# A change to a kernel

A Trainium2 kernel in Tile. Each change is traced through the code before it is run; then its result is given, and at the end why.

## The inputs

From the reference program:

~~~python
D_MODEL = 1024
BATCH = 1
SEQ = 1024
DEPTH = 1
EXPAND = 2
D_MIX = EXPAND * D_MODEL
RET_WIDTH = D_MIX // 2
MLA_WIDTH = D_MIX - RET_WIDTH
RET_V_DIM = 128
RET_QK_DIM = 64
RET_HEADS = RET_WIDTH // RET_V_DIM
MLA_V = 128
MLA_NOPE = 64
MLA_ROPE = 32
MLA_HEADS = MLA_WIDTH // MLA_V
Q_LORA = 384
KV_LORA = 256
CHUNK = 128
Q_BLOCK = 128
ROPE_BASE = 10000.0
EPS = 1e-6
SPLIT_SIZES = (
    RET_HEADS * RET_QK_DIM,
    RET_HEADS * RET_QK_DIM,
    RET_WIDTH,
    RET_WIDTH,
    Q_LORA,
    KV_LORA,
    MLA_ROPE,
    MLA_WIDTH,
)
D_IN = sum(SPLIT_SIZES)
kernel_name = "hybrid_retention_mla_block"
_drawn_inputs = setup_inputs
def setup_inputs(seed: int = 0) -> dict:
    key = jax.random.key(seed)
    ks = jax.random.split(key, 24)
    f32 = jnp.float32
    def nrm(k, shape, scale):
        return jax.random.normal(k, shape, f32) * scale
    def gain(k, shape):
        return 1.0 + 0.02 * jax.random.normal(k, shape, f32)
    x = jax.random.normal(ks[0], (BATCH, SEQ, D_MODEL), f32)
    c = jax.random.normal(ks[1], (BATCH, D_MODEL), f32)
    offsets = jax.random.randint(ks[2], (BATCH, 1), 0, 4096, dtype=jnp.int32)
    positions = jnp.arange(SEQ, dtype=jnp.int32)[None, :] + offsets
    heads = np.arange(RET_HEADS, dtype=np.float32)
    base_logit = jnp.asarray(np.log(2.0 ** (5.0 + heads) - 1.0), f32)
    return {
        "x": x,
        "c": c,
        "positions": positions,
        "norm_w": gain(ks[3], (D_MODEL,)),
        "w_ada": nrm(ks[4], (D_MODEL, 3 * D_MODEL), 0.2 * D_MODEL ** -0.5),
        "b_ada": nrm(ks[5], (3 * D_MODEL,), 0.02),
        "w_in": nrm(ks[6], (D_MODEL, D_IN), D_MODEL ** -0.5),
        "ret_decay_logit_fwd": base_logit + 0.1 * jax.random.normal(ks[7], (RET_HEADS,), f32),
        "ret_decay_logit_bwd": base_logit + 0.1 * jax.random.normal(ks[8], (RET_HEADS,), f32),
        "ret_gn_w": gain(ks[9], (RET_HEADS, RET_V_DIM)),
        "q_norm_w": gain(ks[10], (Q_LORA,)),
        "w_uq": nrm(ks[11], (Q_LORA, MLA_HEADS * (MLA_NOPE + MLA_ROPE)), Q_LORA ** -0.5),
        "kv_norm_w": gain(ks[12], (KV_LORA,)),
        "w_ukv": nrm(ks[13], (KV_LORA, MLA_HEADS * (MLA_NOPE + MLA_V)), KV_LORA ** -0.5),
        "qn_nope_w": gain(ks[14], (MLA_NOPE,)),
        "qn_rope_w": gain(ks[15], (MLA_ROPE,)),
        "kn_nope_w": gain(ks[16], (MLA_NOPE,)),
        "kn_rope_w": gain(ks[17], (MLA_ROPE,)),
        "mla_out_norm_w": gain(ks[18], (MLA_WIDTH,)),
        "w_out": nrm(ks[19], (D_MIX, D_MODEL), D_MIX ** -0.5),
    }
def setup_inputs(seed=0):
    import zlib
    import numpy as np
    out = dict(_drawn_inputs(seed))
    spreads = {}
    factors = {'norm_w': 8.0,
     'b_ada': 3.923,
     'ret_gn_w': 8.0,
     'q_norm_w': 8.0,
     'kv_norm_w': 8.0,
     'qn_nope_w': 8.0,
     'qn_rope_w': 8.0,
     'kn_nope_w': 8.0,
     'kn_rope_w': 8.0,
     'mla_out_norm_w': 8.0}
    for name, (base, spread) in spreads.items():
        noise = np.random.default_rng([zlib.crc32(name.encode()), seed]).standard_normal(out[name].shape)
        drawn = base * np.exp(spread * noise) if base else spread * noise
        out[name] = __import__('jax').numpy.asarray(drawn.astype(out[name].dtype))
    for name, factor in factors.items():
        out[name] = (out[name] * factor).astype(out[name].dtype)
    return out
~~~

## The kernel

This version passes the check below. Parts that the changes do not touch are left out, as marked.

~~~python
from contextlib import ExitStack
import numpy as np
import concourse.bass as bass
import concourse.tile as tile
from concourse import mybir
from concourse.masks import make_identity
F32 = mybir.dt.float32
F32R = mybir.dt.float32r
I32 = mybir.dt.int32
AF = mybir.ActivationFunctionType
ALU = mybir.AluOpType
AX = mybir.AxisListType
PSUM = bass.MemoryType.PSUM
DRAM = bass.MemoryType.DRAM
P = 128
D = 1024
S = 1024
KT = D // P
NT = S // P
H = 8
QL = 384
KL = 256
EPS = 1e-6
MAGIC = 12582912.0
def body(tc, I, O):
    nc = tc.nc
    V, A, G, T, SY = nc.vector, nc.scalar, nc.gpsimd, nc.tensor, nc.sync
    top = ExitStack()
    const = top.enter_context(tc.tile_pool(name="const", bufs=1))
    dram = top.enter_context(tc.tile_pool(name="dram", bufs=1, space=DRAM))
    def ctile(name, cols, dt=F32):
        return const.tile([P, cols], dt, name=name, tag=name)
    sm_in = ctile("small", SMALL_N)
    SY.dma_start(out=sm_in, in_=I["small"])
    pos_i = ctile("pos", NT, I32)
    A.dma_start(out=pos_i, in_=I["pos"])
# ... lines 37 to 39 left out
    ident = ctile("ident", P)
    make_identity(nc, ident)
    ones = ctile("ones", 1)
    V.memset(ones, 1.0)
    neghalf = ctile("neghalf", 24)
# ... lines 45 to 47 left out
    def rstd(out, ms, n):
        e = const.tile([P, 24], F32, name="rs_e", tag="rs_e", bufs=3)
        G.tensor_tensor(out=e[:, :n], in0=ms, in1=epst[:, :n], op=ALU.add)
        G.tensor_tensor(out=out, in0=e[:, :n], in1=neghalf[:, :n], op=ALU.pow)
    def mm3(out, lh, ll, rh, rl, first, last, **kw):
        T.matmul(out, lh, rh, start=first, stop=False, **kw)
        T.matmul(out, lh, rl, start=False, stop=False, **kw)
        T.matmul(out, ll, rh, start=False, stop=last, **kw)
# ... lines 56 to 58 left out
    p_h = s_h.enter_context(tc.tile_pool(name="ph", bufs=1, side="left"))
    p_ring = s_ring.enter_context(tc.tile_pool(name="ring", bufs=7, side="right"))
    def split(raw, shape, tag_h="wh", tag_l="wl", pool=None):
        pool = pool or p_ring
        n = raw.shape[1]
        hi = pool.tile([P, n], F32R, name=tag_h, tag=tag_h)
        lo = pool.tile([P, n], F32R, name=tag_l, tag=tag_l)
        A.copy(out=hi, in_=raw)
        G.tensor_tensor(out=lo, in0=raw, in1=hi, op=ALU.subtract)
        return hi.rearrange(*shape[0], **shape[1]), lo.rearrange(*shape[0], **shape[1])
    def wpage(src, n, k):
        raw = p_ring.tile([P, n], F32, name="wr", tag="wr", bufs=2)
        SY.dma_start(out=raw, in_=src)
        return split(raw, (("p (k n) -> p k n",), {"k": k}))
    ps1 = ExitStack()
    pp = ps1.enter_context(tc.tile_pool(name="ps1", bufs=1, space=PSUM))
    def acc(n=512):
        return pp.tile([P, n], F32, name="acc", tag="acc", bufs=5)
    def sm(n=512):
        return pp.tile([P, n], F32, name="sm", tag="sm", bufs=3)
    hh = [p_h.tile([P, S], F32R, name=f"hh{k}", tag=f"hh{k}") for k in range(KT)]
    hl = [p_h.tile([P, S], F32R, name=f"hl{k}", tag=f"hl{k}") for k in range(KT)]
    modg = ctile("modg", KT)
    s_w = [None] * KT
    ts_ = lambda t: slice(t * P, (t + 1) * P)
    rts = ExitStack()
    p_rc = rts.enter_context(tc.tile_pool(name="rc", bufs=1, side="left"))
    st = ExitStack()
    p_st = st.enter_context(tc.tile_pool(name="start", bufs=1, side="left"))
    p_sc = p_st
    xk = []
    for k in range(KT):
        x_ = p_st.tile([P, S], F32, name=f"x{k}", tag=f"x{k}")
        SY.dma_start(out=x_, in_=I["xT"][k])
        xk.append(x_)
    lg = ctile("lg", 16)
    lt = [ctile(f"lt{i}", 16) for i in range(5)]
    V.scalar_tensor_tensor(out=lt[0], in0=lgt, scalar=-1.0, in1=lgt, op0=ALU.mult, op1=ALU.max)
    A.activation(lt[1], lt[0], AF.Exp, scale=-1.0)
    V.tensor_scalar(out=lt[2], in0=lt[1], scalar1=2.0, scalar2=None, op0=ALU.add)
    V.reciprocal(out=lt[2], in_=lt[2])
    V.tensor_tensor(out=lt[1], in0=lt[1], in1=lt[2], op=ALU.mult)
    V.tensor_tensor(out=lt[2], in0=lt[1], in1=lt[1], op=ALU.mult)
    V.memset(lt[3], 1.0 / 17.0)
    for m in (15, 13, 11, 9, 7, 5, 3, 1):
        V.tensor_tensor(out=lt[3], in0=lt[3], in1=lt[2], op=ALU.mult)
        V.tensor_scalar(out=lt[3], in0=lt[3], scalar1=1.0 / m, scalar2=None, op0=ALU.add)
    V.tensor_tensor(out=lt[3], in0=lt[3], in1=lt[1], op=ALU.mult)
    V.tensor_scalar(out=lt[4], in0=lgt, scalar1=0.0, scalar2=None, op0=ALU.min)
    V.scalar_tensor_tensor(out=lg, in0=lt[3], scalar=-2.0, in1=lt[4], op0=ALU.mult, op1=ALU.add)
    lgs = ctile("lgs", H)
    V.tensor_copy(out=lgs[0:64], in_=lg[0:64, 0:8])
    V.tensor_copy(out=lgs[64:128], in_=lg[64:128, 8:16])
    gch = ctile("gch", H)
    A.activation(gch, lgs, AF.Exp, scale=128.0)
    kfac = const.tile([P, H, 2], F32, name="kfac", tag="kfac")
    A.activation(kfac[:, :, 0], lg[:, 0:8], AF.Exp, scale=rowc[:, 0:1])
    A.activation(kfac[:, :, 1], lg[:, 8:16], AF.Exp, scale=rowc[:, 1:2])
    V.tensor_scalar(out=kfac, in0=kfac, scalar1=0.125, scalar2=None, op0=ALU.mult)
    qfac = p_rc.tile([P, H, P], F32, name="qfac", tag="qfac")
    mask = p_rc.tile([P, H, P], F32, name="mask", tag="mask")
    for h in range(H):
        A.activation(qfac[:, h], rel[:, 2], AF.Exp, scale=lgs[:, h:h + 1])
        mt = p_st.tile([P, P], F32, name="mt", tag="mt", bufs=2)
        m2 = p_st.tile([P, P], F32, name="m2", tag="m2", bufs=2)
        G.tensor_scalar(out=mt, in0=rel[:, 1], scalar1=lg[:, 8 + h:9 + h], scalar2=0.0, op0=ALU.mult, op1=ALU.add)
        G.tensor_scalar(out=m2, in0=rel[:, 0], scalar1=lg[:, h:h + 1], scalar2=0.0, op0=ALU.mult, op1=ALU.add)
        G.tensor_tensor(out=mt, in0=mt, in1=m2, op=ALU.add)
        A.activation(mask[:, h], mt, AF.Exp)
    V.tensor_scalar(out=mask, in0=mask, scalar1=0.125, scalar2=None, op0=ALU.mult)
    sc_col = ctile("sc_col", KT)
    A.activation(sc_col, c_sb, AF.Silu)
    sc = p_sc.tile([P, D], F32, name="sc", tag="sc")
    def bcast_row(dst, r):
        for half in range(2):
            ps = sm()
            for q in range(4):
                t = half * 4 + q
                T.matmul(ps[:, ts_(q)], r[:, t:t + 1].broadcast_to([P, P]), ident, start=True, stop=True)
            A.copy(out=dst[:, half * 512:(half + 1) * 512], in_=ps)
    bcast_row(sc, sc_col)
    sacc = p_st.tile([P, S], F32, name="sacc", tag="rB")
    A.activation(sacc, xk[0], AF.Square)
    for k in range(1, KT):
        sq = p_st.tile([P, S], F32, name="sq", tag="wa", bufs=5)
        A.activation(sq, xk[k], AF.Square)
        V.tensor_tensor(out=sacc, in0=sacc, in1=sq, op=ALU.add)
    ssq = sm(NT)
    for t in range(NT):
        T.matmul(ssq[:, t:t + 1], sacc[:, ts_(t)], ones, start=True, stop=True)
    msq = ctile("msq", NT)
    V.tensor_scalar(out=msq, in0=ssq[:, 0:NT], scalar1=1.0 / D, scalar2=EPS, op0=ALU.mult, op1=ALU.add)
    r_x = ctile("r_x", NT)
    G.tensor_tensor(out=r_x, in0=msq, in1=neghalf[:, :NT], op=ALU.pow)
    rB = p_st.tile([P, S], F32, name="rB", tag="rB")
    bcast_row(rB, r_x)
    def wa_tile(f, pool, bufs):
        wa = pool.tile([P, D], F32, name="wa", tag="wa", bufs=bufs)
        SY.dma_start(out=wa, in_=I["w_ada"][f])
        return wa
    w0 = []
    acc0 = [acc() for _ in range(5)]
    for k in range(KT):
        wa_s = wa_tile(KT + k, p_st, 5)
        wa_b = wa_tile(k, p_st, 5)
        mp = p_st.tile([P, 2], F32, name="mp", tag="mp", bufs=2)
        V.scalar_tensor_tensor(out=wa_s, in0=wa_s, scalar=1.0, in1=sc, op0=ALU.mult, op1=ALU.mult,
                               accum_out=mp[:, 0:1])
        G.tensor_tensor(out=wa_b, in0=wa_b, in1=sc, op=ALU.mult)
        A.activation(wa_b, wa_b, AF.Copy, accum_out=mp[:, 1:2])
        b1 = p_st.tile([P, 3], F32, name="b1", tag="b1", bufs=2)
        V.tensor_scalar(out=b1[:, 0:1], in0=mp[:, 0:1], scalar1=bada[:, KT + k:KT + k + 1], scalar2=1.0,
                        op0=ALU.add, op1=ALU.add)
        V.tensor_tensor(out=b1[:, 1:2], in0=b1[:, 0:1], in1=nw[:, k:k + 1], op=ALU.mult)
        V.tensor_tensor(out=b1[:, 2:3], in0=mp[:, 1:2], in1=bada[:, k:k + 1], op=ALU.add)
        t_ = xk[k]
        V.scalar_tensor_tensor(out=t_, in0=xk[k], scalar=b1[:, 1:2], in1=rB, op0=ALU.mult, op1=ALU.mult)
        A.activation(hh[k], t_, AF.Identity, bias=b1[:, 2:3], scale=1.0)
        V.scalar_tensor_tensor(out=hl[k], in0=t_, scalar=b1[:, 2:3], in1=hh[k], op0=ALU.add, op1=ALU.subtract)
        if k % 2 == 0:
            w0.append(wpage(I["w_ret"][0][k // 2], 1024, 2))
        wh, wl = w0[k // 2]
        for t in range(5):
            mm3(acc0[t], hh[k][:, ts_(t)], hl[k][:, ts_(t)], wh[:, k % 2], wl[:, k % 2], k == 0, k == KT - 1)
    Cr = const.tile([P, NT, 32], F32, name="Cr", tag="Cr")
    Sr = const.tile([P, NT, 32], F32, name="Sr", tag="Sr")
    posf = ctile("posf", NT)
    V.tensor_copy(out=posf, in_=pos_i)
    rtmp = p_st.tile([P, 4, NT, 32], F32, name="rtmp", tag="wa", bufs=5)
    ang, nn, nh, yy = (rtmp[:, j] for j in range(4))
    for t in range(NT):
        V.tensor_scalar(out=ang[:, t], in0=invf, scalar1=posf[:, t:t + 1], scalar2=None, op0=ALU.mult)
    def rnd(out, in_, scale, magic):
        V.tensor_scalar(out=out, in0=in_, scalar1=scale, scalar2=magic, op0=ALU.mult, op1=ALU.add)
        V.tensor_scalar(out=out, in0=out, scalar1=-magic, scalar2=None, op0=ALU.add)
    def axpy(n, cst):
        V.scalar_tensor_tensor(out=yy, in0=n, scalar=-cst, in1=yy, op0=ALU.mult, op1=ALU.add)
    rnd(nn, ang, float(np.float32(1 / (2 * np.pi))), MAGIC)
    rnd(nh, nn, 1.0, MAGIC * 4096.0)
    V.tensor_tensor(out=nn, in0=nn, in1=nh, op=ALU.subtract)
# ... lines 199 to 204 left out
    V.tensor_copy(out=yy, in_=ang)
# ... lines 206 to 212 left out
    V.tensor_scalar(out=yy, in0=yy, scalar1=PI_IN, scalar2=-PI_IN, op0=ALU.min, op1=ALU.max)
    A.activation(Sr, yy, AF.Sin)
    V.scalar_tensor_tensor(out=nn, in0=yy, scalar=-1.0, in1=yy, op0=ALU.mult, op1=ALU.max)
    V.tensor_scalar(out=nn, in0=nn, scalar1=-1.0, scalar2=HALF_PI, op0=ALU.mult, op1=ALU.add)
    A.activation(Cr, nn, AF.Sin)
    st.close()
    p_ret = rts.enter_context(tc.tile_pool(name="ret", bufs=1, side="left"))
    retD = dram.tile([H, P, S], F32, name="retD")
    mgD = dram.tile([H, P, S], F32, name="mgD")
    rbuf = [p_ret.tile([P, 8, 64], F32, name=f"rb{i}", tag=f"rb{i}") for i in range(2)]
    for b_ in rbuf:
        G.memset(b_, 0.0)
    for g in range(4):
        w = w0 if g == 0 else [wpage(I["w_ret"][g][j], 1024, 2) for j in range(4)]
        vv = []
        ST = p_ret.tile([P, NT, 2, P], F32, name="ST", tag="ST")
        sT = [None] * NT
        qdT = [None] * NT
        for t in range(NT):
            if g == 0 and t < 5:
                ps = acc0[t]
            else:
                ps = acc()
                for k in range(KT):
                    wh, wl = w[k // 2]
                    mm3(ps, hh[k][:, ts_(t)], hl[k][:, ts_(t)], wh[:, k % 2], wl[:, k % 2], k == 0, k == KT - 1)
            v_ = p_ret.tile([P, 2, P], F32, name="v", tag="v", bufs=9)
# ... lines 240 to 242 left out
            t1 = p_ret.tile([P, 4, 2, 32], F32, name="t1", tag="t1", bufs=2)
            t2 = p_ret.tile([P, 4, 2, 32], F32, name="t2", tag="t2", bufs=2)
# ... lines 245 to 253 left out
            kd = p_ret.tile([P, 2, 2, 64], F32, name="kd", tag="kd", bufs=2)
# ... lines 255 to 261 left out
            qkT_ = p_ret.tile([P, 4, P], F32, name="qkT", tag="qkT", bufs=2)
            A.copy(out=qkT_.rearrange("p a b -> p (a b)"), in_=tp)
            qdT_ = p_ret.tile([P, 2, P], F32, name="qdT", tag="qdT", bufs=8)
# ... lines 265 to 269 left out
            sT_ = p_ret.tile([P, 2, P], F32, name="sT", tag="sT", bufs=8)
# ... lines 271 to 293 left out
        sg = p_ret.tile([P, 2, S], F32, name="sg", tag="sg")
# ... lines 295 to 303 left out
        for half in range(2):
            mv = p_ret.tile([P, 4, 2, 2], F32, name="mv", tag="mv", bufs=2)
            ob = []
            for q in range(4):
# ... lines 308 to 313 left out
                o_ = p_ret.tile([P, 2, P], F32, name="o", tag="o", bufs=5)
                A.copy(out=o_.rearrange("p h d -> p (h d)"), in_=op)
                for h in range(2):
                    bs = p_ret.tile([P, 6], F32, name="bs", tag="bs", bufs=4)
# ... lines 318 to 320 left out
            rst = p_ret.tile([P, 4, 2], F32, name="rst", tag="rst", bufs=2)
# ... lines 322 to 326 left out
            for h in range(2):
# ... lines 328 to 330 left out
                ro = p_ret.tile([P, 512], F32, name="ro", tag="ro", bufs=2)
# ... lines 332 to 338 left out
    p_lat = s_lat.enter_context(tc.tile_pool(name="lat", bufs=1, side="right"))
    lw = ExitStack()
    p_lw = lw.enter_context(tc.tile_pool(name="latw", bufs=1, side="right"))
    cqh = [p_lat.tile([P, S], F32R, name=f"cqh{j}", tag=f"cqh{j}") for j in range(3)]
    cql = [p_lat.tile([P, S], F32R, name=f"cql{j}", tag=f"cql{j}") for j in range(3)]
    ckh = [p_lat.tile([P, S], F32R, name=f"ckh{j}", tag=f"ckh{j}") for j in range(2)]
    ckl = [p_lat.tile([P, S], F32R, name=f"ckl{j}", tag=f"ckl{j}") for j in range(2)]
    mtab = {}
    for i, (nm, tab) in enumerate((("Cq", Cr), ("Sq", Sr), ("Ck", Cr), ("Sk", Sr))):
        m = p_lat.tile([P, NT, 2, 16], F32, name=nm, tag=nm)
        w_ = rw[:, 32 * (i // 2):32 * (i // 2) + 32].rearrange("p (a d) -> p a d", a=2)
        V.tensor_tensor(out=m, in0=tab[:, :, 0:32:2].unsqueeze(2).broadcast_to([P, NT, 2, 16]),
                        in1=w_.unsqueeze(1).broadcast_to([P, NT, 2, 16]), op=ALU.mult)
        mtab[nm] = m
    krp = p_lat.tile([P, NT, 2, 16], F32, name="krp", tag="krp")
    def mla_rope(out, x, Ct, St, n, pool):
        t1 = pool.tile([P, n, 2, 16], F32, name=f"rp1_{n}", tag=f"rp1_{n}", bufs=2)
        t2 = pool.tile([P, n, 2, 16], F32, name=f"rp2_{n}", tag=f"rp2_{n}", bufs=2)
        V.tensor_tensor(out=t1, in0=x, in1=Ct.unsqueeze(1).broadcast_to([P, n, 2, 16]), op=ALU.mult)
        V.tensor_tensor(out=t2, in0=x, in1=St.unsqueeze(1).broadcast_to([P, n, 2, 16]), op=ALU.mult)
        G.tensor_tensor(out=out[:, :, 0], in0=t1[:, :, 0], in1=t2[:, :, 1], op=ALU.subtract)
        G.tensor_tensor(out=out[:, :, 1], in0=t1[:, :, 1], in1=t2[:, :, 0], op=ALU.add)
    for unit in range(2):
        nm, parts_, his, los, wts = (("w_cq", ((0, 384),), cqh, cql, qnw),
                                     ("w_ckv", ((0, 256), (256, 288)), ckh, ckl, kvnw))[unit]
        n = parts_[-1][1]
        w = [wpage(I[nm][j], 2 * n, 2) for j in range(4)]
        for half in range(2):
            nrm = []
            for q in range(4):
# ... lines 369 to 374 left out
                ss = p_lw.tile([P, 2], F32, name="ss", tag="ss", bufs=2)
                for i, (c0, c1) in enumerate(parts_):
                    jk = p_lw.tile([P, 384], F32, name="jk", tag="jk", bufs=1)
# ... lines 378 to 380 left out
                rr = p_lw.tile([P, 2], F32, name="rr", tag="rr", bufs=2)
                G.tensor_tensor(out=rr[:, :np_], in0=ss[:, :np_], in1=neghalf[:, :np_], op=ALU.pow)
                a_ = p_lw.tile([P, 384], F32, name="cn", tag="cn", bufs=6)
# ... lines 384 to 398 left out
    sc2 = p_lw.tile([P, D], F32, name="sc2", tag="sc2")
    bcast_row(sc2, sc_col)
    for k in range(KT):
        wa = wa_tile(16 + k, p_lw, 1)
        V.scalar_tensor_tensor(out=wa, in0=wa, scalar=1.0, in1=sc2, op0=ALU.mult, op1=ALU.mult,
                               accum_out=modg[:, k:k + 1])
    V.tensor_tensor(out=modg, in0=modg, in1=bada[:, 16:24], op=ALU.add)
    for n in range(4):
        wg = [wpage(I["w_mg"][n][j], 1024, 4) for j in range(2)]
        for h in range(2):
            for half in range(2):
# ... lines 410 to 415 left out
                mo = p_lw.tile([P, 512], F32, name="mo", tag="mo", bufs=2)
                A.activation(mo, ps, AF.Silu)
                V.tensor_scalar(out=mo, in0=mo, scalar1=monw[:, 2 * n + h:2 * n + h + 1], scalar2=None, op0=ALU.mult)
                SY.dma_start(out=mgD[2 * n + h, :, sl], in_=mo)
    wuq = [wpage(I["w_uq"][j], 768, 1) for j in range(3)]
    wkv = [[wpage(I["w_ukv"][j][z], 768, 1) for z in range(2)] for j in range(2)]
    s_h.close()
    lw.close()
    s_v, s_qk, s_uw = ExitStack(), ExitStack(), ExitStack()
    p_v = s_v.enter_context(tc.tile_pool(name="pv", bufs=1, side="left"))
    p_qk = s_qk.enter_context(tc.tile_pool(name="pqk", bufs=1, side="left"))
    p_uw = s_uw.enter_context(tc.tile_pool(name="uw", bufs=1, side="left"))
    vall = p_v.tile([P, H, S], F32, name="vall", tag="vall")
    sqa = p_v.tile([P, S], F32, name="sqa", tag="sqa")
    qs = [p_qk.tile([P, H, 96], F32, name=f"qs{t}", tag=f"qs{t}") for t in range(NT)]
    ks = [p_qk.tile([P, H, 96], F32, name=f"ks{t}", tag=f"ks{t}") for t in range(NT)]
    for t in range(NT):
        pq = [acc(384), acc(384)]
        pk = acc()
        for z in range(2):
            for j in range(3):
                wh, wl = wuq[j]
                c_ = slice(384 * z, 384 * z + 384)
                mm3(pq[z], cqh[j][:, ts_(t)], cql[j][:, ts_(t)], wh[:, 0, c_], wl[:, 0, c_], j == 0, j == 2)
        for j in range(2):
            wh, wl = wkv[j][0]
            mm3(pk, ckh[j][:, ts_(t)], ckl[j][:, ts_(t)], wh[:, 0, 0:512], wl[:, 0, 0:512], j == 0, j == 1)
        ss = p_uw.tile([P, 24], F32, name="ss2", tag="ss2", bufs=2)
        for z in range(2):
            sq = p_ring.tile([P, 384], F32, name="sq2", tag="wr", bufs=2)
            A.activation(sq, pq[z], AF.Square, scale=0.125)
            sv = sq.rearrange("p (h d) -> p h d", h=4)
            V.tensor_reduce(out=ss[:, 4 * z:4 * z + 4], in_=sv[:, :, 0:64], op=ALU.add, axis=AX.X)
            V.tensor_reduce(out=ss[:, 16 + 4 * z:20 + 4 * z], in_=sv[:, :, 64:96], op=ALU.add, axis=AX.X)
        sq = p_ring.tile([P, 512], F32, name="sq3", tag="wr", bufs=2)
        A.activation(sq, pk, AF.Square, scale=0.125)
        V.tensor_reduce(out=ss[:, 8:16], in_=sq.rearrange("p (h d) -> p h d", h=8), op=ALU.add, axis=AX.X)
        V.tensor_scalar(out=ss[:, 0:16], in0=ss[:, 0:16], scalar1=EPS, scalar2=None, op0=ALU.add)
        V.tensor_scalar(out=ss[:, 16:24], in0=ss[:, 16:24], scalar1=2.0, scalar2=EPS, op0=ALU.mult, op1=ALU.add)
        rr = p_uw.tile([P, 24], F32, name="rr2", tag="rr2", bufs=2)
        G.tensor_tensor(out=rr, in0=ss, in1=neghalf, op=ALU.pow)
        qr = p_uw.tile([P, H, 2, 16], F32, name="qr", tag="qr", bufs=2)
        for z in range(2):
            hs = slice(4 * z, 4 * z + 4)
            pv_ = pq[z].rearrange("p (h d) -> p h d", h=4)
            V.tensor_tensor(out=qs[t][:, hs, 0:64], in0=pv_[:, :, 0:64],
                            in1=rr[:, hs].unsqueeze(2).broadcast_to([P, 4, 64]), op=ALU.mult)
            V.tensor_tensor(out=qr[:, hs].rearrange("p h a d -> p h (a d)"), in0=pv_[:, :, 64:96],
                            in1=rr[:, 16 + 4 * z:20 + 4 * z].unsqueeze(2).broadcast_to([P, 4, 32]), op=ALU.mult)
        V.tensor_tensor(out=ks[t][:, :, 0:64], in0=pk.rearrange("p (h d) -> p h d", h=8),
                        in1=rr[:, 8:16].unsqueeze(2).broadcast_to([P, 8, 64]), op=ALU.mult)
        mla_rope(qs[t][:, :, 64:96].rearrange("p h (a d) -> p h a d", a=2), qr,
                 mtab["Cq"][:, t], mtab["Sq"][:, t], 8, p_uw)
        A.copy(out=ks[t][:, :, 64:96], in_=krp[:, t].rearrange("p a d -> p (a d)").unsqueeze(1).broadcast_to([P, 8, 32]))
    for t in range(NT):
        for z, c0, n, h0 in ((0, 512, 256, 0), (1, 0, 512, 2), (1, 512, 256, 6)):
            ps = acc(n)
            for j in range(2):
                wh, wl = wkv[j][z]
# ... lines 475 to 481 left out
    p_at = at.enter_context(tc.tile_pool(name="att", bufs=1, side="right"))
    pps = at.enter_context(tc.tile_pool(name="ps2", bufs=2, space=PSUM))
    sc_ = 96.0 ** -0.5
    for h in range(H):
        hb = h * 96
        T4 = {}
        for nm, src, col in (("q", qs, 0), ("k", ks, 1)):
            hi = p_at.tile([96, S], F32R, name=nm + "h", tag=nm + "h", bufs=2)
            lo = p_at.tile([96, S], F32R, name=nm + "l", tag=nm + "l", bufs=2)
            for half in range(2):
                tp = pps.tile([P, 512], F32, name="pt", tag="pt")
                for q in range(4):
                    T.transpose(tp[0:96, ts_(q)], src[half * 4 + q][:, h], ident)
                sl = slice(half * 512, half * 512 + 512)
                A.activation(hi[:, sl], tp[0:96], AF.Copy, scale=qk96[0:96, col:col + 1])
                V.scalar_tensor_tensor(out=lo[:, sl], in0=tp[0:96], scalar=qk96[0:96, col:col + 1], in1=hi[:, sl],
                                       op0=ALU.mult, op1=ALU.subtract)
            T4[nm] = (hi, lo)
        (qh, ql), (kh, kl) = T4["q"], T4["k"]
        vh = p_at.tile([P, S], F32R, name="vh", tag="vh", bufs=2)
        vl = p_at.tile([P, S], F32R, name="vl", tag="vl", bufs=2)
        A.copy(out=vh, in_=vall[:, h])
        G.tensor_tensor(out=vl, in0=vall[:, h], in1=vh, op=ALU.subtract)
        for i in range(NT):
            sp = pps.tile([P, S], F32, name="sp", tag="sp")
            for half in range(2):
                sl = slice(half * 512, half * 512 + 512)
                mm3(sp[:, sl], qh[:, ts_(i)], ql[:, ts_(i)], kh[:, sl], kl[:, sl], True, True)
            st_ = p_at.tile([P, 4], F32, name="st", tag="st", bufs=4)
            V.tensor_reduce(out=st_[:, 0:1], in_=sp, op=ALU.max, axis=AX.X)
            V.tensor_scalar(out=st_[:, 1:2], in0=st_[:, 0:1], scalar1=-sc_, scalar2=None, op0=ALU.mult)
            pr = p_at.tile([P, S], F32, name="pr", tag="pr", bufs=3)
            A.activation(pr, sp, AF.Exp, bias=st_[:, 1:2], scale=sc_, accum_out=st_[:, 2:3])
            V.reciprocal(out=st_[:, 3:4], in_=st_[:, 2:3])
            G.tensor_scalar(out=pr, in0=pr, scalar1=st_[:, 3:4], scalar2=0.0, op0=ALU.mult, op1=ALU.add)
            if i % 2 == 0:
                ph = [p_at.tile([P, 4, 256], F32R, name="ph", tag="ph", bufs=4) for _ in range(2)]
                pl = [p_at.tile([P, 4, 256], F32R, name="pl", tag="pl", bufs=4) for _ in range(2)]
            c_ = slice((i % 2) * P, (i % 2) * P + P)
            for half in range(2):
                tp = pps.tile([P, 512], F32, name="pt", tag="pt")
                for q in range(4):
                    T.transpose(tp[:, ts_(q)], pr[:, ts_(half * 4 + q)], ident)
                tv = tp.rearrange("p (a b) -> p a b", a=4)
                A.copy(out=ph[half][:, :, c_], in_=tv)
                V.tensor_tensor(out=pl[half][:, :, c_], in0=tv, in1=ph[half][:, :, c_], op=ALU.subtract)
            if i % 2:
                po = pps.tile([P, 256], F32, name="po", tag="po")
                for j in range(NT):
                    mm3(po, vh[:, ts_(j)], vl[:, ts_(j)], ph[j // 4][:, j % 4], pl[j // 4][:, j % 4], j == 0, j == NT - 1)
                A.copy(out=vall[:, h, 256 * (i // 2):256 * (i // 2) + 256], in_=po)
        if h == 0:
            A.activation(sqa, vall[:, h], AF.Square)
        else:
            sq = p_at.tile([P, S], F32, name="sqh", tag="sqh")
            A.activation(sq, vall[:, h], AF.Square)
            G.tensor_tensor(out=sqa, in0=sqa, in1=sq, op=ALU.add)
        if "dbg_att" in O:
            SY.dma_start(out=O["dbg_att"][h], in_=vall[:, h])
        mg = p_at.tile([P, S], F32, name="mg", tag="mg")
        SY.dma_start(out=mg, in_=mgD[h])
        G.tensor_tensor(out=vall[:, h], in0=vall[:, h], in1=mg, op=ALU.mult)
    s_qk.close()
    s_w3 = ExitStack()
    p_w3 = s_w3.enter_context(tc.tile_pool(name="w3", bufs=1, side="left"))
    def w3page(f, half):
        raw = p_w3.tile([P, D], F32, name="wr3", tag="wr3", bufs=2)
        SY.dma_start(out=raw, in_=I["w_out"][f][half])
        hi = p_w3.tile([P, D], F32R, name="wh3", tag="wh3", bufs=2)
        lo = p_w3.tile([P, D], F32R, name="wl3", tag="wl3", bufs=2)
        A.copy(out=hi, in_=raw)
        G.tensor_tensor(out=lo, in0=raw, in1=hi, op=ALU.subtract)
        return hi, lo
# ... lines 555 to 557 left out
    p_ot = ot.enter_context(tc.tile_pool(name="ot", bufs=1, side="right"))
    pp3 = ot.enter_context(tc.tile_pool(name="ps3", bufs=1, space=PSUM))
    oh = [p_ot.tile([P, S], F32R, name=f"oh{k}", tag=f"oh{k}") for k in range(16)]
    ol = [p_ot.tile([P, S], F32R, name=f"ol{k}", tag=f"ol{k}") for k in range(16)]
    for k in range(KT):
        raw = p_w3.tile([P, S], F32, name="wr3", tag="wr3", bufs=2)
        SY.dma_start(out=raw, in_=retD[k])
        A.copy(out=oh[k], in_=raw)
        eng = V if k % 2 == 0 else G
        eng.tensor_tensor(out=ol[k], in0=raw, in1=oh[k], op=ALU.subtract)
    def yacc():
        return pp3.tile([P, 512], F32, name="y", tag="y", bufs=6)
    def half_product(ys, page, half):
        hi, lo = page
        for z in range(2):
            sl = slice(z * 512, z * 512 + 512)
            for k in range(KT):
                mm3(ys[z], hi[:, ts_(k)], lo[:, ts_(k)], oh[8 * half + k][:, sl], ol[8 * half + k][:, sl],
                    half == 0 and k == 0, half == 1 and k == KT - 1)
    def finish(f, ys):
        for z in range(2):
            sl = slice(z * 512, z * 512 + 512)
            xt = p_w3.tile([P, 512], F32, name="xt", tag="xt", bufs=2)
            SY.dma_start(out=xt, in_=I["xT"][f][:, sl])
            V.scalar_tensor_tensor(out=xt, in0=ys[z], scalar=modg[:, f:f + 1], in1=xt, op0=ALU.mult, op1=ALU.add)
            SY.dma_start(out=O["out"][ts_(f), sl], in_=xt)
# ... lines 584 to 588 left out
    sm3 = pp3.tile([P, NT], F32, name="sm3", tag="sm3", bufs=2)
# ... lines 590 to 592 left out
    V.tensor_scalar(out=ms3, in0=sm3, scalar1=1.0 / 1024, scalar2=EPS, op0=ALU.mult, op1=ALU.add)
    r3 = ctile("r3", NT)
    G.tensor_tensor(out=r3, in0=ms3, in1=neghalf[:, :NT], op=ALU.pow)
    rb3 = sqa
    for z in range(2):
        ps = pp3.tile([P, 512], F32, name="sm3", tag="sm3", bufs=2)
# ... lines 599 to 601 left out
        A.copy(out=rb3[:, z * 512:z * 512 + 512], in_=ps)
    for h in range(H):
        u = p_w3.tile([P, S], F32, name="wr3", tag="wr3", bufs=2)
        V.tensor_tensor(out=u, in0=vall[:, h], in1=rb3, op=ALU.mult)
        A.copy(out=oh[8 + h], in_=u)
# ... lines 607 to 620 left out
SMALL, SMALL_N = {}, 0
# ... lines 622 to 625 left out
TWO_PI = 2 * np.pi
PI_IN = 3.1415925
HALF_PI = float(np.float32(np.pi / 2))
def layout(x, c, positions, norm_w, w_ada, b_ada, w_in, ret_decay_logit_fwd, ret_decay_logit_bwd, ret_gn_w,
           q_norm_w, w_uq, kv_norm_w, w_ukv, qn_nope_w, qn_rope_w, kn_nope_w, kn_rope_w, mla_out_norm_w, w_out):
    col = lambda a: np.ascontiguousarray(a.reshape(-1, P).T)
    i = np.arange(P, dtype=np.float32)
    a = {}
    a["xT"] = x[0].T.reshape(KT, P, S)
    a["c"] = col(c[0])
    a["pos"] = col(positions[0])
    a["norm_w"] = col(norm_w)
    a["b_ada"] = col(b_ada)
    a["w_ada"] = w_ada.T.reshape(24, P, D)
# ... lines 640 to 676 left out
def kernel(**inputs):
    import concourse.bacc as bacc
    from concourse.bass_utils import run_bass_kernel_spmd
    arrays = layout(**{n: np.asarray(a) for n, a in inputs.items()})
    nc = bacc.Bacc("TRN2", target_bir_lowering=False, num_devices=1)
    ins = {n: nc.dram_tensor(n, a.shape, mybir.dt.from_np(a.dtype), kind="ExternalInput").ap()
           for n, a in arrays.items()}
    outs = {"out": nc.dram_tensor("out", (D, S), F32, kind="ExternalOutput").ap()}
    with tile.TileContext(nc, schedule_with_timeline_sim=True) as tc:
        body(tc, ins, outs)
    r = run_bass_kernel_spmd(nc, [arrays], core_ids=[0])
    return np.ascontiguousarray(r.results[0]["out"].T)[None]
~~~

## The check

Each version is built for the chip and then run in the instruction-level simulator with its race detector on. The run must end, and the outputs must be finite and agree with the reference within bounds. A version can fail by a data race, a semaphore race, a deadlock, NaN or inf, wrong values, a read of memory that it has not written, or a refusal by the build. The simulator fills memory that was never written with NaN and refuses most reads of bytes that still belong to an earlier tile. Tile gives a tile its slot at its first write; tiles of one tag take their slots in the order in which the code first writes them, while other ready work may be reordered; a deadlock over slots is found when the kernel is built. The race detector takes semaphore waits and drains, with what follows from them, as order. Queue order serves between TensorE's matmuls and transposes, except in the row-tile case below; on another engine it does not order a compute instruction's write after an earlier compute instruction's read, whatever the distance. It also counts as data races, when nothing orders them, two engines on one PSUM bank and 32-partition quadrant, reads included; two matmuls from different row tiles of one tiling mode into one bank and quadrant; and two Pool instructions in which different Q7 cores both read or both write the same 16 partitions, the cores being counted from each operand's start partition. A wait on an engine's compute instruction covers its earlier compute instructions. Most reads of SBUF or PSUM bytes last written under another tensor's name are refused, padding included.

## Change 1, to the kernel above

~~~diff
--- before.py
+++ after.py
@@ -73,9 +73,9 @@
     ps1 = ExitStack()
     pp = ps1.enter_context(tc.tile_pool(name="ps1", bufs=1, space=PSUM))
     def acc(n=512):
-        return pp.tile([P, n], F32, name="acc", tag="acc", bufs=5)
+        return pp.tile([P, n], F32, name="acc", tag="acc", bufs=NB0)
     def sm(n=512):
-        return pp.tile([P, n], F32, name="sm", tag="sm", bufs=3)
+        return pp.tile([P, n], F32, name="sm", tag="sm", bufs=8 - NB0)
     hh = [p_h.tile([P, S], F32R, name=f"hh{k}", tag=f"hh{k}") for k in range(KT)]
     hl = [p_h.tile([P, S], F32R, name=f"hl{k}", tag=f"hl{k}") for k in range(KT)]
     modg = ctile("modg", KT)
@@ -86,11 +86,11 @@
     st = ExitStack()
     p_st = st.enter_context(tc.tile_pool(name="start", bufs=1, side="left"))
     p_sc = p_st
-    xk = []
-    for k in range(KT):
-        x_ = p_st.tile([P, S], F32, name=f"x{k}", tag=f"x{k}")
-        SY.dma_start(out=x_, in_=I["xT"][k])
-        xk.append(x_)
+    xt_ = []
+    for t in range(NT):
+        x_ = p_st.tile([P, D], F32, name="x", tag="xw", bufs=7)
+        SY.dma_start(out=x_, in_=I["x"][ts_(t)])
+        xt_.append(x_)
     lg = ctile("lg", 16)
     lt = [ctile(f"lt{i}", 16) for i in range(5)]
     V.scalar_tensor_tensor(out=lt[0], in0=lgt, scalar=-1.0, in1=lgt, op0=ALU.mult, op1=ALU.max)
@@ -137,54 +137,60 @@
                 T.matmul(ps[:, ts_(q)], r[:, t:t + 1].broadcast_to([P, P]), ident, start=True, stop=True)
             A.copy(out=dst[:, half * 512:(half + 1) * 512], in_=ps)
     bcast_row(sc, sc_col)
-    sacc = p_st.tile([P, S], F32, name="sacc", tag="rB")
-    A.activation(sacc, xk[0], AF.Square)
-    for k in range(1, KT):
-        sq = p_st.tile([P, S], F32, name="sq", tag="wa", bufs=5)
-        A.activation(sq, xk[k], AF.Square)
-        V.tensor_tensor(out=sacc, in0=sacc, in1=sq, op=ALU.add)
-    ssq = sm(NT)
+    xn = p_st.tile([P, KT, S], F32, name="xn", tag="xn")
+    r_x = ctile("r_x", NT)
+    msq = ctile("msq", NT)
     for t in range(NT):
-        T.matmul(ssq[:, t:t + 1], sacc[:, ts_(t)], ones, start=True, stop=True)
-    msq = ctile("msq", NT)
-    V.tensor_scalar(out=msq, in0=ssq[:, 0:NT], scalar1=1.0 / D, scalar2=EPS, op0=ALU.mult, op1=ALU.add)
-    r_x = ctile("r_x", NT)
-    G.tensor_tensor(out=r_x, in0=msq, in1=neghalf[:, :NT], op=ALU.pow)
-    rB = p_st.tile([P, S], F32, name="rB", tag="rB")
-    bcast_row(rB, r_x)
+        sq = p_st.tile([P, D], F32, name="sq", tag="sq")
+        A.activation(sq, xt_[t], AF.Square, accum_out=msq[:, t:t + 1])
+        V.tensor_scalar(out=msq[:, t:t + 1], in0=msq[:, t:t + 1], scalar1=1.0 / D, scalar2=EPS, op0=ALU.mult, op1=ALU.add)
+        G.tensor_tensor(out=r_x[:, t:t + 1], in0=msq[:, t:t + 1], in1=neghalf[:, 0:1], op=ALU.pow)
+        V.tensor_scalar(out=xt_[t], in0=xt_[t], scalar1=r_x[:, t:t + 1], scalar2=None, op0=ALU.mult)
+        for z in range(2):
+            ps = acc()
+            for q in range(4):
+                T.transpose(ps[:, ts_(q)], xt_[t][:, ts_(4 * z + q)], ident)
+            dst, src = xn[:, 4 * z:4 * z + 4, ts_(t)], ps.rearrange("p (a b) -> p a b", a=4)
+            if z == 0:
+                A.copy(out=dst, in_=src)
+            else:
+                V.tensor_copy(out=dst, in_=src)
     def wa_tile(f, pool, bufs):
-        wa = pool.tile([P, D], F32, name="wa", tag="wa", bufs=bufs)
+        wa = pool.tile([P, D], F32, name="wa", tag="xw", bufs=bufs)
         SY.dma_start(out=wa, in_=I["w_ada"][f])
         return wa
     w0 = []
-    acc0 = [acc() for _ in range(5)]
+    acc0 = [acc() for _ in range(NB0)]
     for k in range(KT):
-        wa_s = wa_tile(KT + k, p_st, 5)
-        wa_b = wa_tile(k, p_st, 5)
+        wa_s = wa_tile(KT + k, p_st, 7)
+        wa_b = wa_tile(k, p_st, 7)
         mp = p_st.tile([P, 2], F32, name="mp", tag="mp", bufs=2)
         V.scalar_tensor_tensor(out=wa_s, in0=wa_s, scalar=1.0, in1=sc, op0=ALU.mult, op1=ALU.mult,
                                accum_out=mp[:, 0:1])
-        G.tensor_tensor(out=wa_b, in0=wa_b, in1=sc, op=ALU.mult)
-        A.activation(wa_b, wa_b, AF.Copy, accum_out=mp[:, 1:2])
+        if k < 2:
+            V.scalar_tensor_tensor(out=wa_b, in0=wa_b, scalar=1.0, in1=sc, op0=ALU.mult, op1=ALU.mult,
+                                   accum_out=mp[:, 1:2])
+        else:
+            G.tensor_tensor(out=wa_b, in0=wa_b, in1=sc, op=ALU.mult)
+            A.activation(wa_b, wa_b, AF.Copy, accum_out=mp[:, 1:2])
         b1 = p_st.tile([P, 3], F32, name="b1", tag="b1", bufs=2)
         V.tensor_scalar(out=b1[:, 0:1], in0=mp[:, 0:1], scalar1=bada[:, KT + k:KT + k + 1], scalar2=1.0,
                         op0=ALU.add, op1=ALU.add)
         V.tensor_tensor(out=b1[:, 1:2], in0=b1[:, 0:1], in1=nw[:, k:k + 1], op=ALU.mult)
         V.tensor_tensor(out=b1[:, 2:3], in0=mp[:, 1:2], in1=bada[:, k:k + 1], op=ALU.add)
-        t_ = xk[k]
-        V.scalar_tensor_tensor(out=t_, in0=xk[k], scalar=b1[:, 1:2], in1=rB, op0=ALU.mult, op1=ALU.mult)
-        A.activation(hh[k], t_, AF.Identity, bias=b1[:, 2:3], scale=1.0)
-        V.scalar_tensor_tensor(out=hl[k], in0=t_, scalar=b1[:, 2:3], in1=hh[k], op0=ALU.add, op1=ALU.subtract)
+        V.tensor_scalar(out=xn[:, k], in0=xn[:, k], scalar1=b1[:, 1:2], scalar2=b1[:, 2:3], op0=ALU.mult, op1=ALU.add)
+        A.copy(out=hh[k], in_=xn[:, k])
+        V.tensor_tensor(out=hl[k], in0=xn[:, k], in1=hh[k], op=ALU.subtract)
         if k % 2 == 0:
             w0.append(wpage(I["w_ret"][0][k // 2], 1024, 2))
         wh, wl = w0[k // 2]
-        for t in range(5):
+        for t in range(NB0):
             mm3(acc0[t], hh[k][:, ts_(t)], hl[k][:, ts_(t)], wh[:, k % 2], wl[:, k % 2], k == 0, k == KT - 1)
     Cr = const.tile([P, NT, 32], F32, name="Cr", tag="Cr")
     Sr = const.tile([P, NT, 32], F32, name="Sr", tag="Sr")
     posf = ctile("posf", NT)
     V.tensor_copy(out=posf, in_=pos_i)
-    rtmp = p_st.tile([P, 4, NT, 32], F32, name="rtmp", tag="wa", bufs=5)
+    rtmp = p_st.tile([P, 4, NT, 32], F32, name="rtmp", tag="xw", bufs=7)
     ang, nn, nh, yy = (rtmp[:, j] for j in range(4))
     for t in range(NT):
         V.tensor_scalar(out=ang[:, t], in0=invf, scalar1=posf[:, t:t + 1], scalar2=None, op0=ALU.mult)
@@ -229,7 +235,7 @@
         sT = [None] * NT
         qdT = [None] * NT
         for t in range(NT):
-            if g == 0 and t < 5:
+            if g == 0 and t < NB0:
                 ps = acc0[t]
             else:
                 ps = acc()
@@ -418,7 +424,10 @@
                 V.tensor_scalar(out=mo, in0=mo, scalar1=monw[:, 2 * n + h:2 * n + h + 1], scalar2=None, op0=ALU.mult)
                 SY.dma_start(out=mgD[2 * n + h, :, sl], in_=mo)
     wuq = [wpage(I["w_uq"][j], 768, 1) for j in range(3)]
-    wkv = [[wpage(I["w_ukv"][j][z], 768, 1) for z in range(2)] for j in range(2)]
+    wkv = [[None, None], [None, None]]
+    for z in range(2):
+        for j in range(2):
+            wkv[j][z] = wpage(I["w_ukv"][j][z], 768, 1)
     s_h.close()
     lw.close()
     s_v, s_qk, s_uw = ExitStack(), ExitStack(), ExitStack()
@@ -430,42 +439,37 @@
     qs = [p_qk.tile([P, H, 96], F32, name=f"qs{t}", tag=f"qs{t}") for t in range(NT)]
     ks = [p_qk.tile([P, H, 96], F32, name=f"ks{t}", tag=f"ks{t}") for t in range(NT)]
     for t in range(NT):
-        pq = [acc(384), acc(384)]
-        pk = acc()
+        ss = p_uw.tile([P, 24], F32, name="ss2", tag="ss2", bufs=2)
         for z in range(2):
+            ps = acc(384)
             for j in range(3):
                 wh, wl = wuq[j]
                 c_ = slice(384 * z, 384 * z + 384)
-                mm3(pq[z], cqh[j][:, ts_(t)], cql[j][:, ts_(t)], wh[:, 0, c_], wl[:, 0, c_], j == 0, j == 2)
+                mm3(ps, cqh[j][:, ts_(t)], cql[j][:, ts_(t)], wh[:, 0, c_], wl[:, 0, c_], j == 0, j == 2)
+            hs = slice(4 * z, 4 * z + 4)
+            pv_ = ps.rearrange("p (h d) -> p h d", h=4)
+            A.copy(out=qs[t][:, hs], in_=pv_)
+            sq = p_ring.tile([P, 4, 96], F32, name="sq2", tag="wr", bufs=2)
+            A.activation(sq, pv_, AF.Square, scale=0.125)
+            V.tensor_reduce(out=ss[:, hs], in_=sq[:, :, 0:64], op=ALU.add, axis=AX.X)
+            V.tensor_reduce(out=ss[:, 16 + 4 * z:20 + 4 * z], in_=sq[:, :, 64:96], op=ALU.add, axis=AX.X)
+        ps = acc()
         for j in range(2):
             wh, wl = wkv[j][0]
-            mm3(pk, ckh[j][:, ts_(t)], ckl[j][:, ts_(t)], wh[:, 0, 0:512], wl[:, 0, 0:512], j == 0, j == 1)
-        ss = p_uw.tile([P, 24], F32, name="ss2", tag="ss2", bufs=2)
-        for z in range(2):
-            sq = p_ring.tile([P, 384], F32, name="sq2", tag="wr", bufs=2)
-            A.activation(sq, pq[z], AF.Square, scale=0.125)
-            sv = sq.rearrange("p (h d) -> p h d", h=4)
-            V.tensor_reduce(out=ss[:, 4 * z:4 * z + 4], in_=sv[:, :, 0:64], op=ALU.add, axis=AX.X)
-            V.tensor_reduce(out=ss[:, 16 + 4 * z:20 + 4 * z], in_=sv[:, :, 64:96], op=ALU.add, axis=AX.X)
-        sq = p_ring.tile([P, 512], F32, name="sq3", tag="wr", bufs=2)
+            mm3(ps, ckh[j][:, ts_(t)], ckl[j][:, ts_(t)], wh[:, 0, 0:512], wl[:, 0, 0:512], j == 0, j == 1)
+        pk = ps.rearrange("p (h d) -> p h d", h=8)
+        A.copy(out=ks[t][:, :, 0:64], in_=pk)
+        sq = p_ring.tile([P, H, 64], F32, name="sq3", tag="wr", bufs=2)
         A.activation(sq, pk, AF.Square, scale=0.125)
-        V.tensor_reduce(out=ss[:, 8:16], in_=sq.rearrange("p (h d) -> p h d", h=8), op=ALU.add, axis=AX.X)
+        V.tensor_reduce(out=ss[:, 8:16], in_=sq, op=ALU.add, axis=AX.X)
         V.tensor_scalar(out=ss[:, 0:16], in0=ss[:, 0:16], scalar1=EPS, scalar2=None, op0=ALU.add)
         V.tensor_scalar(out=ss[:, 16:24], in0=ss[:, 16:24], scalar1=2.0, scalar2=EPS, op0=ALU.mult, op1=ALU.add)
         rr = p_uw.tile([P, 24], F32, name="rr2", tag="rr2", bufs=2)
         G.tensor_tensor(out=rr, in0=ss, in1=neghalf, op=ALU.pow)
-        qr = p_uw.tile([P, H, 2, 16], F32, name="qr", tag="qr", bufs=2)
-        for z in range(2):
-            hs = slice(4 * z, 4 * z + 4)
-            pv_ = pq[z].rearrange("p (h d) -> p h d", h=4)
-            V.tensor_tensor(out=qs[t][:, hs, 0:64], in0=pv_[:, :, 0:64],
-                            in1=rr[:, hs].unsqueeze(2).broadcast_to([P, 4, 64]), op=ALU.mult)
-            V.tensor_tensor(out=qr[:, hs].rearrange("p h a d -> p h (a d)"), in0=pv_[:, :, 64:96],
-                            in1=rr[:, 16 + 4 * z:20 + 4 * z].unsqueeze(2).broadcast_to([P, 4, 32]), op=ALU.mult)
-        V.tensor_tensor(out=ks[t][:, :, 0:64], in0=pk.rearrange("p (h d) -> p h d", h=8),
-                        in1=rr[:, 8:16].unsqueeze(2).broadcast_to([P, 8, 64]), op=ALU.mult)
-        mla_rope(qs[t][:, :, 64:96].rearrange("p h (a d) -> p h a d", a=2), qr,
-                 mtab["Cq"][:, t], mtab["Sq"][:, t], 8, p_uw)
+        for x_, r0, n in ((qs[t][:, :, 0:64], 0, 64), (qs[t][:, :, 64:96], 16, 32), (ks[t][:, :, 0:64], 8, 64)):
+            V.tensor_tensor(out=x_, in0=x_, in1=rr[:, r0:r0 + 8].unsqueeze(2).broadcast_to([P, 8, n]), op=ALU.mult)
+        qr = qs[t][:, :, 64:96].rearrange("p h (a d) -> p h a d", a=2)
+        mla_rope(qr, qr, mtab["Cq"][:, t], mtab["Sq"][:, t], 8, p_uw)
         A.copy(out=ks[t][:, :, 64:96], in_=krp[:, t].rearrange("p a d -> p (a d)").unsqueeze(1).broadcast_to([P, 8, 32]))
     for t in range(NT):
         for z, c0, n, h0 in ((0, 512, 256, 0), (1, 0, 512, 2), (1, 512, 256, 6)):
@@ -482,65 +486,95 @@
     p_at = at.enter_context(tc.tile_pool(name="att", bufs=1, side="right"))
     pps = at.enter_context(tc.tile_pool(name="ps2", bufs=2, space=PSUM))
     sc_ = 96.0 ** -0.5
-    for h in range(H):
-        hb = h * 96
-        T4 = {}
-        for nm, src, col in (("q", qs, 0), ("k", ks, 1)):
-            hi = p_at.tile([96, S], F32R, name=nm + "h", tag=nm + "h", bufs=2)
-            lo = p_at.tile([96, S], F32R, name=nm + "l", tag=nm + "l", bufs=2)
-            for half in range(2):
-                tp = pps.tile([P, 512], F32, name="pt", tag="pt")
+    def prep(h):
+        ops = {}
+        def tr(nm, src, col, half):
+            def go():
+                if half == 0:
+                    ops[nm] = (p_at.tile([96, S], F32R, name=nm + "h", tag=nm + "h", bufs=2),
+                               p_at.tile([96, S], F32R, name=nm + "l", tag=nm + "l", bufs=2))
+                hi, lo = ops[nm]
+                tp = pps.tile([P, 512], F32, name="pt", tag="pt", bufs=PT)
                 for q in range(4):
                     T.transpose(tp[0:96, ts_(q)], src[half * 4 + q][:, h], ident)
                 sl = slice(half * 512, half * 512 + 512)
                 A.activation(hi[:, sl], tp[0:96], AF.Copy, scale=qk96[0:96, col:col + 1])
                 V.scalar_tensor_tensor(out=lo[:, sl], in0=tp[0:96], scalar=qk96[0:96, col:col + 1], in1=hi[:, sl],
                                        op0=ALU.mult, op1=ALU.subtract)
-            T4[nm] = (hi, lo)
-        (qh, ql), (kh, kl) = T4["q"], T4["k"]
-        vh = p_at.tile([P, S], F32R, name="vh", tag="vh", bufs=2)
-        vl = p_at.tile([P, S], F32R, name="vl", tag="vl", bufs=2)
-        A.copy(out=vh, in_=vall[:, h])
-        G.tensor_tensor(out=vl, in0=vall[:, h], in1=vh, op=ALU.subtract)
-        for i in range(NT):
-            sp = pps.tile([P, S], F32, name="sp", tag="sp")
-            for half in range(2):
-                sl = slice(half * 512, half * 512 + 512)
-                mm3(sp[:, sl], qh[:, ts_(i)], ql[:, ts_(i)], kh[:, sl], kl[:, sl], True, True)
-            st_ = p_at.tile([P, 4], F32, name="st", tag="st", bufs=4)
-            V.tensor_reduce(out=st_[:, 0:1], in_=sp, op=ALU.max, axis=AX.X)
-            V.tensor_scalar(out=st_[:, 1:2], in0=st_[:, 0:1], scalar1=-sc_, scalar2=None, op0=ALU.mult)
-            pr = p_at.tile([P, S], F32, name="pr", tag="pr", bufs=3)
-            A.activation(pr, sp, AF.Exp, bias=st_[:, 1:2], scale=sc_, accum_out=st_[:, 2:3])
-            V.reciprocal(out=st_[:, 3:4], in_=st_[:, 2:3])
-            G.tensor_scalar(out=pr, in0=pr, scalar1=st_[:, 3:4], scalar2=0.0, op0=ALU.mult, op1=ALU.add)
-            if i % 2 == 0:
-                ph = [p_at.tile([P, 4, 256], F32R, name="ph", tag="ph", bufs=4) for _ in range(2)]
-                pl = [p_at.tile([P, 4, 256], F32R, name="pl", tag="pl", bufs=4) for _ in range(2)]
-            c_ = slice((i % 2) * P, (i % 2) * P + P)
-            for half in range(2):
-                tp = pps.tile([P, 512], F32, name="pt", tag="pt")
-                for q in range(4):
-                    T.transpose(tp[:, ts_(q)], pr[:, ts_(half * 4 + q)], ident)
-                tv = tp.rearrange("p (a b) -> p a b", a=4)
-                A.copy(out=ph[half][:, :, c_], in_=tv)
-                V.tensor_tensor(out=pl[half][:, :, c_], in0=tv, in1=ph[half][:, :, c_], op=ALU.subtract)
-            if i % 2:
-                po = pps.tile([P, 256], F32, name="po", tag="po")
-                for j in range(NT):
-                    mm3(po, vh[:, ts_(j)], vl[:, ts_(j)], ph[j // 4][:, j % 4], pl[j // 4][:, j % 4], j == 0, j == NT - 1)
-                A.copy(out=vall[:, h, 256 * (i // 2):256 * (i // 2) + 256], in_=po)
+            return go
+        def vsplit():
+            vh = p_at.tile([P, S], F32R, name="vh", tag="vh", bufs=2)
+            vl = p_at.tile([P, S], F32R, name="vl", tag="vl", bufs=2)
+            A.copy(out=vh, in_=vall[:, h])
+            G.tensor_tensor(out=vl, in0=vall[:, h], in1=vh, op=ALU.subtract)
+            ops["v"] = (vh, vl)
+        return ops, [tr("k", ks, 1, 0), tr("k", ks, 1, 1), tr("q", qs, 0, 0), tr("q", qs, 0, 1), vsplit]
+    def scores(ops, i):
+        (qh, ql), (kh, kl) = ops["q"], ops["k"]
+        sp = pps.tile([P, S], F32, name="sp", tag="sp")
+        for half in range(2):
+            sl = slice(half * 512, half * 512 + 512)
+            mm3(sp[:, sl], qh[:, ts_(i)], ql[:, ts_(i)], kh[:, sl], kl[:, sl], True, True)
+        st_ = p_at.tile([P, 4], F32, name="st", tag="st", bufs=4)
+        V.tensor_reduce(out=st_[:, 0:1], in_=sp, op=ALU.max, axis=AX.X)
+        V.tensor_scalar(out=st_[:, 1:2], in0=st_[:, 0:1], scalar1=-sc_, scalar2=None, op0=ALU.mult)
+        pr = p_at.tile([P, S], F32, name="pr", tag="pr", bufs=2 + SKEW)
+        A.activation(pr, sp, AF.Exp, bias=st_[:, 1:2], scale=sc_, accum_out=st_[:, 2:3])
+        V.reciprocal(out=st_[:, 3:4], in_=st_[:, 2:3])
+        G.tensor_scalar(out=pr, in0=pr, scalar1=st_[:, 3:4], scalar2=0.0, op0=ALU.mult, op1=ALU.add)
+        return pr
+    pbuf = {}
+    def turn(pr, i):
+        if i % 2 == 0:
+            pbuf["h"] = [p_at.tile([P, 4, 256], F32R, name="ph", tag="ph", bufs=4) for _ in range(2)]
+            pbuf["l"] = [p_at.tile([P, 4, 256], F32R, name="pl", tag="pl", bufs=4) for _ in range(2)]
+        ph, pl = pbuf["h"], pbuf["l"]
+        c_ = slice((i % 2) * P, (i % 2) * P + P)
+        for half in range(2):
+            tp = pps.tile([P, 512], F32, name="pt", tag="pt", bufs=PT)
+            for q in range(4):
+                T.transpose(tp[:, ts_(q)], pr[:, ts_(half * 4 + q)], ident)
+            tv = tp.rearrange("p (a b) -> p a b", a=4)
+            A.copy(out=ph[half][:, :, c_], in_=tv)
+            V.tensor_tensor(out=pl[half][:, :, c_], in0=tv, in1=ph[half][:, :, c_], op=ALU.subtract)
+    def values(ops, h, i):
+        vh, vl = ops["v"]
+        ph, pl = pbuf["h"], pbuf["l"]
+        po = pps.tile([P, 256], F32, name="po", tag="po", bufs=PO)
+        for j in range(NT):
+            mm3(po, vh[:, ts_(j)], vl[:, ts_(j)], ph[j // 4][:, j % 4], pl[j // 4][:, j % 4], j == 0, j == NT - 1)
+        A.copy(out=vall[:, h, 256 * (i // 2):256 * (i // 2) + 256], in_=po)
+    def head_end(h):
         if h == 0:
             A.activation(sqa, vall[:, h], AF.Square)
         else:
             sq = p_at.tile([P, S], F32, name="sqh", tag="sqh")
             A.activation(sq, vall[:, h], AF.Square)
             G.tensor_tensor(out=sqa, in0=sqa, in1=sq, op=ALU.add)
-        if "dbg_att" in O:
-            SY.dma_start(out=O["dbg_att"][h], in_=vall[:, h])
         mg = p_at.tile([P, S], F32, name="mg", tag="mg")
         SY.dma_start(out=mg, in_=mgD[h])
         G.tensor_tensor(out=vall[:, h], in0=vall[:, h], in1=mg, op=ALU.mult)
+    cur, todo = prep(0)
+    for p_ in todo:
+        p_()
+    heads, queue = {0: cur}, []
+    for n in range(H * NT + SKEW):
+        h, i = divmod(n, NT)
+        if n < H * NT:
+            if i == 0 and h + 1 < H:
+                heads[h + 1], todo = prep(h + 1)
+            pr = scores(heads[h], i)
+        if n >= SKEW:
+            lh, li, lp = queue.pop(0)
+            turn(lp, li)
+            if li % 2:
+                values(heads[lh], lh, li)
+            if li == NT - 1:
+                head_end(lh)
+        if n < H * NT:
+            if h + 1 < H and 1 <= i <= 5:
+                todo[i - 1]()
+            queue.append((h, i, pr))
     s_qk.close()
     s_w3 = ExitStack()
     p_w3 = s_w3.enter_context(tc.tile_pool(name="w3", bufs=1, side="left"))
@@ -623,6 +657,8 @@
                ("qk96", 2), ("rope_w", 64), ("mla_out_norm_w", H), ("rowc", 8), ("invf", 32), ("rel", 3 * P)):
     SMALL[_n] = (SMALL_N, _w)
     SMALL_N += _w
+PT, PO, SKEW = 3, 1, 2
+NB0 = 6
 TWO_PI = 2 * np.pi
 PI_IN = 3.1415925
 HALF_PI = float(np.float32(np.pi / 2))
@@ -631,6 +667,7 @@
     col = lambda a: np.ascontiguousarray(a.reshape(-1, P).T)
     i = np.arange(P, dtype=np.float32)
     a = {}
+    a["x"] = x[0]
     a["xT"] = x[0].T.reshape(KT, P, S)
     a["c"] = col(c[0])
     a["pos"] = col(positions[0])
~~~

### Trace

1. The hunks, in order.
 - PSUM pool `ps1`: `acc` goes from 5 to `NB0` slots and `sm` from 3 to `8 - NB0`.
 - Input: `x0..x7` (eight tags) become eight tiles of tag `xw`, 7 slots, loaded from `I["x"]`.
 - Norm: `sacc`, `sq` in `wa`, and `rB` are removed. New are `xn [P, KT, S]`, `sq [P, D]` in its own tag, per-column `msq`/`r_x`, and transposes through `acc`.
 - `wa_tile` and `rtmp` move to tag `xw`. `acc0` has `NB0` tiles. The k loop works on `xn[:, k]`.
 - `t < NB0` in the retention loop.
 - `wkv` pages are made z first.
 - The q/k stage copies PSUM to `qs`/`ks`, scales them in place, and calls `mla_rope` in place.
 - Attention becomes `prep`, `scores`, `turn`, `values`, `head_end` with a queue of `SKEW`.
 - Constants `PT, PO, SKEW = 3, 1, 2` and `NB0 = 6`, and `a["x"] = x[0]`.

2. PSUM in `ps1`. One slot of 512 fp32 is one bank: 6 + 2 = 8 banks, the whole of PSUM. The names `NB0` and `PT` are module globals read at call time, so their position after `body` is harmless. In the transpose loop, t = 0 uses acc slots 0 and 1, t = 7 uses the fifteenth and sixteenth tiles, and each is freed by its copy. Then `acc0` takes six. The next `acc()` is g = 0, t = 6, which needs `acc0[0]` released by its readers at t = 0. Those readers need only earlier SBUF. Whether three `sm` tiles must live together is in left-out lines. In the printed `bcast_row` only one is needed at a time.

3. Slots of `xw`. The first trips write x0..x6 into seven slots. x7 needs x0 released, which happens after the transposes of t = 0. `wa_s` at k = 0 then needs x1 released. The norm loop waits on no `w_ada` DMA, so no cycle closes here. At k = 7 sixteen `wa` tiles have passed, and `rtmp` (4*8*32 = 1024 fp32) fits the same slot size. No slot is read before its DMA or its first full write.

4. Values of the norm. `msq[:, t:t+1]` is the row sum over D from `accum_out`, then 1/D and EPS, then power -0.5. `xt_[t]` holds tokens in partitions, so the scalar per partition is correct. Transpose q of half z puts features 128(4z+q).. in partitions and tokens in columns, and the copy lands in `xn[:, 4z+q, ts_(t)]`. All eight t fill every column of `xn[:, k]`. For k, `xn*b1[1] + b1[2]` equals the old formula; `hh` rounds it and `hl` holds the remainder. `I["x"]` is created by `kernel` from every array in `layout`, so the new input exists.

5. SBUF at the start phase. Three large left pools and the ring are open together. Is there room for a larger `p_st`? In bytes per partition:
 - `ph`: 16 tiles of 4096 = 65536.
 - `rc`: `qfac` 4096 + `mask` 4096 = 8192.
 - `ring`: `wh` 7*4096, `wl` 7*4096, `wr` 2*4096 = 65536. The widest page is 1024 fp32, and the diff leaves `bufs=7` alone.
 - `start` before: x 32768, `wa` 20480, `sc` 4096, `rB` 4096, `mt`/`m2` 2048, making 63488.
 - `start` after: `xw` 28672, `xn` 32768, `sq` 4096, `sc` 4096, `mt`/`m2` 2048, making 71680.
 `mp` and `b1` add at least 40 bytes more in either version.

6. The sum without constants after the change is 65536 + 8192 + 65536 + 71680 = 210944. The Trainium skill's SBUF page gives 224 KiB active less 16 KiB of descriptor scratch, about 208 KiB = 212992 bytes. That leaves 2048 bytes for the `const` pool. The printed part of the `SMALL` table alone has 2 + 64 + 8 + 8 + 32 + 384 = 498 columns = 1992 bytes. `ident` adds 512, and `Cr` and `Sr` add 1024 each. These printed tiles make 4552 bytes, so the total is at least 215496, over the limit by 2504 bytes. The unseen small entries, `lg`, `lt0..4`, `neghalf`, `rs_e` and the rest only raise it, to roughly 217000.

7. The same sum for the passing version is 202752 + 4552 = 207304, plus about 2 KB of small tiles. That is about 209300, under 212992, so the arithmetic agrees with a version that builds. Could something be closed in time? `st.close()` comes only after the `Sin` activations. `p_h` and `p_ring` are opened before, and `hh` and `wpage` are used inside the k loop together with `xn`. All four pools are live at once, left and right sides growing toward each other. No printed line lessens the total.

8. q/k stage. `qs[t][:, hs]` is fully written by `A.copy` for z = 0 and 1, and `ks[t][:, :, 0:64]` by the other copy, before the V multiply. `rr` columns are 0..7 for q nope, 8..15 for k and 16..23 for q rope, which matches the writers of `ss`. In `mla_rope`, V reads `x` into `t1` and `t2` first. G then writes `out`, reading only `t1` and `t2`, so the alias is safe through the tracked dependency. PSUM readers A and A are one engine. `wkv` order: seven pages in seven slots, every use after all are made.

9. Attention. Banks: `pt` 3, `sp` 2*2 = 4, `po` 1 = 8. Trip n = 0 and 1 score and do not turn, n = 2 turns (0,0), n = 63 scores (7,7) and turns (7,5), and n = 65 turns (7,7). `pr` has 4 slots with at most 3 live. `prep(h+1)` runs at i = 1..5. At n = 8(h+1), `scores` uses ops whose "q" and "k" were made at i = 1..4. `vh` for h+1 is split at i = 5 and read from i = 3 of the next head on, while `values` for head h writes only `vall[:, h]`. With two slots of `kh`, the new head's tile replaces head h-1, whose scores ended earlier. The pools come to 84 KiB on the left and 104 KiB on the right, which fits.

10. Weighing. The dataflow steps close. The `sm` reduction stays open for unseen lines. The start-phase total in step 6 is certain on every schedule and is met during the build, before anything runs. The main doubt is the exact usable limit, since a limit of the full 224 KiB would let about 217000 bytes fit. The forecast is a refusal for lack of SBUF space.

Verdict before the run: the build refuses it (chance of passing: 14 in 100).

### Result

The version was refused by the build.

~~~text
ValueError: Not enough space for pool "start" with 70.125 kb per partition, max_allocated=0 in MemoryType.SB. There was 65.875 kb per partition left
  Pool allocated at kernel.py:87
  line 723, in kernel: body(tc, ins, outs)
  line 654, in body: top.close()
~~~

## Trying a fix

Steps 5 and 6 found this fault. The message's 70.125 kb for `start` is step 5's 71680 plus 128 bytes for `mp` and `b1`; 65.875 kb is left, so 4352 bytes must go. Dropping two 4096-byte `xw` slots supplies that; dropping one would not.

~~~diff
--- before.py
+++ after.py
@@ -89,5 +89,5 @@
     xt_ = []
     for t in range(NT):
-        x_ = p_st.tile([P, D], F32, name="x", tag="xw", bufs=7)
+        x_ = p_st.tile([P, D], F32, name="x", tag="xw", bufs=5)
         SY.dma_start(out=x_, in_=I["x"][ts_(t)])
         xt_.append(x_)
@@ -163,6 +163,6 @@
     acc0 = [acc() for _ in range(NB0)]
     for k in range(KT):
-        wa_s = wa_tile(KT + k, p_st, 7)
-        wa_b = wa_tile(k, p_st, 7)
+        wa_s = wa_tile(KT + k, p_st, 5)
+        wa_b = wa_tile(k, p_st, 5)
         mp = p_st.tile([P, 2], F32, name="mp", tag="mp", bufs=2)
         V.scalar_tensor_tensor(out=wa_s, in0=wa_s, scalar=1.0, in1=sc, op0=ALU.mult, op1=ALU.mult,
@@ -191,5 +191,5 @@
     posf = ctile("posf", NT)
     V.tensor_copy(out=posf, in_=pos_i)
-    rtmp = p_st.tile([P, 4, NT, 32], F32, name="rtmp", tag="xw", bufs=7)
+    rtmp = p_st.tile([P, 4, NT, 32], F32, name="rtmp", tag="xw", bufs=5)
     ang, nn, nh, yy = (rtmp[:, j] for j in range(4))
     for t in range(NT):
~~~

`start` falls to 71808 - 8192 = 63616 bytes, 62.125 kb, under 65.875. With five `xw` slots, x5 waits for the transposes of x0, which need no later tile, and each k trip holds two `wa` tiles, so no cycle closes. The attention pools fit by step 9. What remains is a second fault that the refusal hid, chiefly two `sm` banks in left-out retention lines; that is the main weight against. Chance of passing: 80 in 100.

The patched version passed the check.

The pass confirms that `start` at 63616 bytes fits, exactly the size of the pool before the change, and that no second fault met the check; it was not run on a chip. The worry about two `sm` banks, a guess at left-out lines, did not come true. The patch cures the fault and gives up two of the seven `xw` staging slots. One slot each for `mt` and `m2` plus one `xw` slot fewer would free 5120, untested.

## Why change 1 failed

The deciding rule is that a pool reserves every slot of every tag for as long as it is open, and that all pools open together must fit a partition.

Before the change the eight x tiles were normalised in place, and the `sq` squares shared tag `wa`. That pool fitted with 3840 bytes to spare. The change stages x in `xw`, keeps the whole transposed copy in `xn` and gives the squares their own `sq`, while `ph`, `rc` and `ring` stay open.

On a chip. The build refuses this version, so no program exists and nothing reaches a chip.

The trace in hindsight. The forecast was right. Steps 5 and 6 decided it by adding the live pools, and both hold.

Step 6's floor of 2504 bytes over is consistent with the true 4352, and its rough 217000 gives about 4000 over. Step 5's "at least 40 bytes more" is 128 in the message's total.

Step 10 doubted the usable limit; the refusal settles that. With 208 KiB usable, the space left implies about 6272 bytes of `const`, near step 7's 4552 plus "about 2 KB".

The small constants, the `sm` use in step 2 and the pools open in step 9 rested partly on left-out lines. The patched version keeps six `acc` and two `sm` slots and leaves attention as changed, so its pass answers those questions for the simulator.

To carry over. When a change adds or enlarges a tile, a tag or a slot count in a pool, add up in bytes every pool open together with it, with slot counts, padding and constants, against the usable space per partition.
